# A change to a kernel

A Trainium2 kernel in Tile for eight cores. Each change is traced through the code before it is run; then its result is given, and at the end why.

## The inputs

From the reference program:

~~~python
D_MODEL = 1024
BATCH = 1
SEQ = 1024
DEPTH = 1
D_MIX = D_MODEL
HEAD_DIM = 128
GM_HEADS = 4
GM_WIDTH = GM_HEADS * HEAD_DIM
GM_CHUNK = 128
DN_HEADS = 4
DN_DK = 128
DN_DV = 128
DN_KEY = DN_HEADS * DN_DK
DN_VAL = DN_HEADS * DN_DV
DN_CHUNK = 64
CONV_W = 4
D_IN = 2 * GM_WIDTH + 2 * DN_KEY + 2 * DN_VAL + 2 * DN_HEADS
N_EXPERTS = 32
TOP_K = 4
D_FF = D_MODEL
SWIGLU_LIMIT = 7.0
SWIGLU_ALPHA = 1.702
MOE_BLOCK = 128
EPS = 1e-6
kernel_name = "hymba_gmlp_gdn_moe_layer"
_drawn_inputs = setup_float32
def setup_float32(seed: int = 0) -> dict:
    key = jax.random.key(0)
    ks = jax.random.split(key, 20)
    f32 = jnp.float32
    nrm = lambda k, shape, scale: jax.random.normal(k, shape, f32) * scale
    gain = lambda k, shape: 1.0 + 0.02 * jax.random.normal(k, shape, f32)
    dt = jnp.exp(jax.random.uniform(ks[8], (DEPTH, DN_HEADS), f32, np.log(1e-3), np.log(1e-1)))
    return {
        "x": nrm(ks[0], (BATCH, SEQ, D_MODEL), 1.0),
        "norm_mix_g": gain(ks[1], (DEPTH, D_MODEL)),
        "w_in": nrm(ks[2], (DEPTH, D_MODEL, D_IN), D_MODEL ** -0.5),
        "gm_norm_g": gain(ks[3], (DEPTH, GM_HEADS, HEAD_DIM)),
        "gm_ws": nrm(ks[4], (DEPTH, GM_HEADS, GM_CHUNK, GM_CHUNK), GM_CHUNK ** -0.5),
        "gm_bs": gain(ks[5], (DEPTH, GM_HEADS, GM_CHUNK)),
        "dn_conv_w": nrm(ks[6], (DEPTH, CONV_W, 3 * DN_KEY), CONV_W ** -0.5),
        "dn_a_log": jnp.log(jax.random.uniform(ks[7], (DEPTH, DN_HEADS), f32, 1.0, 16.0)),
        "dn_dt_bias": dt + jnp.log(-jnp.expm1(-dt)),
        "dn_norm_g": gain(ks[9], (DEPTH, DN_DV)),
        "w_out": nrm(ks[10], (DEPTH, D_MIX, D_MODEL), D_MIX ** -0.5),
        "norm_ffn_g": gain(ks[11], (DEPTH, D_MODEL)),
        "router_w": nrm(ks[12], (DEPTH, D_MODEL, N_EXPERTS), D_MODEL ** -0.5),
        "router_b": nrm(ks[13], (DEPTH, N_EXPERTS), 0.01),
        "exp_w_gu": nrm(ks[14], (DEPTH, N_EXPERTS, D_MODEL, 2 * D_FF), D_MODEL ** -0.5),
        "exp_b_gu": nrm(ks[15], (DEPTH, N_EXPERTS, 2 * D_FF), 0.01),
        "exp_w_down": nrm(ks[16], (DEPTH, N_EXPERTS, D_FF, D_MODEL), D_FF ** -0.5),
        "exp_b_down": nrm(ks[17], (DEPTH, N_EXPERTS, D_MODEL), 0.01),
        "final_norm_g": gain(ks[18], (D_MODEL,)),
    }
def setup_float32(seed=0):
    import zlib
    import numpy as np
    out = dict(_drawn_inputs(seed))
    spreads = {}
    factors = {'gm_norm_g': 2.924, 'exp_b_gu': 8.0, 'exp_b_down': 8.0, 'final_norm_g': 2.9}
    for name, (base, spread) in spreads.items():
        noise = np.random.default_rng([zlib.crc32(name.encode()), seed]).standard_normal(out[name].shape)
        drawn = base * np.exp(spread * noise) if base else spread * noise
        out[name] = __import__('jax').numpy.asarray(drawn.astype(out[name].dtype))
    for name, factor in factors.items():
        out[name] = (out[name] * factor).astype(out[name].dtype)
    return out
def setup_inputs():
    return {k: jnp.asarray(v).astype(jnp.bfloat16) for k, v in setup_float32(0).items()}
~~~

## The kernel

This version passes the check below. Parts that the changes do not touch are left out, as marked.

~~~python
import concourse.bass as bass
from concourse import mybir
from concourse.libnrt import PhysicalAddress, get_dma_mask_from_physical, logical_to_physical_core_id
F32 = mybir.dt.float32
BF = mybir.dt.bfloat16
U32 = mybir.dt.uint32
I32 = mybir.dt.int32
AF = mybir.ActivationFunctionType
OP = mybir.AluOpType
PSUM = bass.MemoryType.PSUM
GROUPS = [list(range(8))]
EPS = 1e-6
W = 256
NJ = W // 128
NEARLY = 5
NLATER = 3
TRASH = 1024
def input_shard_spec():
    ax = ("core_a", "core_b", "hbm")
    return {
        "exp_w_gu": (None, ax, None, None),
        "exp_b_gu": (None, ax, None),
        "exp_w_down": (None, ax, None, None),
    }
def kernel(tc, ins, outs):
    nc = tc.nc
    out = outs[0]
    V, A, G, T, S = nc.vector, nc.scalar, nc.gpsimd, nc.tensor, nc.sync
    pid = nc.partition_id()
    head = pid // 2
    half = pid % 2
    chunk = half * 4 + head
    hn_all = nc.dram_tensor("hn_all", [1024, 1024], BF)
    partial = [nc.dram_tensor(f"partial{n}", [1024 + 128, 512], BF) for n in range(2)]
    const_cm = tc.tile_pool(name="const", bufs=1)
    const = const_cm.__enter__()
    wpool_cm = tc.tile_pool(name="wexp", bufs=5)
    wpool = wpool_cm.__enter__()
    ps_cm = tc.tile_pool(name="ps", bufs=8, space=PSUM)
    psp = ps_cm.__enter__()
    def ps(shape, dt=F32):
        return psp.tile(shape, dt, name="psb", tag="psb")
    def cst(shape, dt, name):
        return const.tile(shape, dt, name=name, tag=name)
    tables = {"switch": None, "used": []}
    def nosync(first, then):
        tc.add_manual_dep(then.ins, first.ins.name,
                          mybir.DependencyInfo(mybir.DependencyClass.NoSync, mybir.DependencyReason.DATA),
                          reason="activation table")
    def table(name):
        sw = A.preload_act_table_set(name)
        for u in tables["used"]:
            nosync(u, sw)
        if tables["switch"] is not None:
            nosync(tables["switch"], sw)
        tables["switch"], tables["used"] = sw, []
    def act_fn(*args, **kw):
        r_ = A.activation(*args, **kw)
        nosync(tables["switch"], r_)
        tables["used"].append(r_)
        return r_
    def rsqrt(out_, in_, scale):
        p = out_.shape[0]
        act_fn(out_, in_, AF.Ln, bias=epsc[0:p, :], scale=scale)
        act_fn(out_, out_, AF.Exp, scale=-0.5)
    x = ins["x"]
    w3 = ins["w_in"][0].rearrange("(k p) c -> p k c", p=128)
    S1 = tc.tile_pool(name="s1", bufs=1)
    cur = [S1.__enter__()]
    def sb(shape, dt, name, tag=None):
        return cur[0].tile(shape, dt, name=name, tag=tag or name)
# ... lines 72 to 86 left out
    SE = tc.tile_pool(name="se", bufs=1, side="right")
# ... lines 88 to 91 left out
    rows = sb([32, 128], BF, "rows")
# ... lines 93 to 136 left out
    wexp = [[None] * 3 for _ in range(4)]
    def expert_part(n):
        e, i = n // 3, n % 3
        if i < 2:
            return ins["exp_w_gu"][0, e].rearrange("(k p) c -> p k c", p=128)[:, :, i * 1024:(i + 1) * 1024]
        return ins["exp_w_down"][0, e].rearrange("(k p) c -> p k c", p=128)
    def load_expert_part(n, pool, after=None):
        wtile = pool.tile([128, 8, 1024], BF, name="wexp", tag="wexp")
        if after is not None:
            G.tensor_copy(wtile[:, 0:8:4, 0:1], after)
        for k in range(0, 8, 4):
            S.dma_start(wtile[:, k:k + 4, :], expert_part(n)[:, k:k + 4, :])
        wexp[n // 3][n % 3] = wtile
# ... lines 150 to 156 left out
    id_bf = cst([128, 128], BF, "id_bf")
    G.affine_select(out=id_bf[:], in_=ones_bf[:], pattern=[[-1, 128]], compare_op=OP.is_equal,
                    fill=0.0, base=0, channel_multiplier=1)
# ... lines 160 to 165 left out
    G.affine_select(out=tri[:], in_=ones_f[:], pattern=[[1, 128]], compare_op=OP.is_ge, fill=0.0,
                    base=0, channel_multiplier=-1)
    G.affine_select(out=gtx[:], in_=ones_f[:], pattern=[[-1, 128]], compare_op=OP.is_ge, fill=0.0,
                    base=-1, channel_multiplier=1)
# ... lines 170 to 191 left out
        pt = ps([128, 4, 128], BF)
# ... lines 193 to 210 left out
        G.affine_select(out=v_, in_=v_, pattern=[[-2 * s_, nb], [0, 2 * s_]], compare_op=OP.is_ge, fill=0.0,
                        base=-s_, channel_multiplier=1)
        G.affine_select(out=v_, in_=v_, pattern=[[2 * s_, nb], [0, 2 * s_]], compare_op=OP.is_ge, fill=0.0,
                        base=2 * s_ - 1, channel_multiplier=-1)
        G.affine_select(out=v_, in_=v_, pattern=[[0, nb], [-1, 2 * s_]], compare_op=OP.is_ge, fill=0.0,
                        base=s_ - 1, channel_multiplier=0)
# ... lines 217 to 220 left out
    table("gelu_and_others")
    def project(i):
        pa = ps([128, 260])
        pb = ps([128, 256])
        for k in range(8):
            T.matmul(pa[:, 0:259], lhsT=wqkv[:, k, i, :], rhs=xT[:, k, 0:259], start=(k == 0), stop=(k == 7))
            T.matmul(pb[:], lhsT=wqkv[:, k, i, :], rhs=xT[:, k, 259:515], start=(k == 0), stop=(k == 7))
        A.activation(pre[:, i, 0:259], pa[:, 0:259], AF.Copy)
        V.tensor_copy(pre[:, i, 259:515], pb[:])
    def convolve(i):
        pc = ps([128, 512])
        for j in range(4):
            T.matmul(pc[:], lhsT=dg[:, i, j, :], rhs=pre[:, i, j:j + 512], start=(j == 0), stop=(j == 3))
        act_fn(th[:, i, :], pc[:], AF.Tanh)
        V.scalar_tensor_tensor(act[:, i, :], th[:, i, :], 1.0, pc[:], OP.add, OP.mult)
    zs = sb([128, 4, 128], F32, "zs")
    zt = sb([128, 4, 128], F32, "zt")
    def project_z(c):
        pz = ps([128, 130])
        for k in range(8):
            T.matmul(pz[:], lhsT=xT[:, k, 3 + c * 128:131 + c * 128], rhs=wz[:, k, :], start=(k == 0), stop=(k == 7))
        act_fn(zt[:, c, :], pz[:, 0:128], AF.Tanh, scale=0.5)
        V.scalar_tensor_tensor(zs[:, c, :], zt[:, c, :], 1.0, pz[:, 0:128], OP.add, OP.mult)
        V.tensor_copy(ab[:, c, :], pz[:, 128:130])
# ... lines 245 to 275 left out
    V.tensor_reduce(out=gss[:], in_=gsq[:].rearrange("p (h c) -> p h c", c=128), op=OP.add, axis=mybir.AxisListType.X)
# ... lines 277 to 286 left out
    V.tensor_tensor(wsT[:], pw[:], tri[:].unsqueeze(1).to_broadcast([128, 4, 128]), OP.mult)
    def gmlp_tail():
        pg = ps([128, 4, 128])
        for h in range(4):
            T.matmul(pg[:, h, :], lhsT=wsT[:, h, :], rhs=vn[:, h * 128:(h + 1) * 128], start=True, stop=True)
        mixa = sb([128, 4, 128], BF, "mixa")
        for h in range(4):
            V.scalar_tensor_tensor(mixa[:, h, :], pg[:, h, :], bs[:, h:h + 1], gu_[:, h * 128:(h + 1) * 128], OP.add, OP.mult)
        pm = ps([128, 4, 128], BF)
        for h in range(4):
            T.transpose(pm[:, h, :], mixa[:, h, :], id_bf[:])
        A.activation(mixT[:, 0:4, :], pm[:], AF.Copy)
# ... lines 299 to 302 left out
    bgu = cst([128, 64], F32, "bgu")
# ... lines 304 to 307 left out
    wpool2_cm = tc.tile_pool(name="wexp2", bufs=NLATER, reuse_waits="tile", side="right")
    wpool2 = wpool2_cm.__enter__()
    SG = tc.tile_pool(name="sg", bufs=1, reuse_waits="tile", side="right")
# ... lines 311 to 375 left out
    LT = sb([128, 4, 128], BF, "LT")
# ... lines 377 to 392 left out
    DD = [[sb([128, 2, 2, 128], BF, f"DD{g2}{i}") for i in range(2)] for g2 in range(2)]
# ... lines 394 to 422 left out
    Q = sb([128, 4, 128], BF, "Q")
    MT = sb([128, 4, 128], BF, "MT")
# ... lines 425 to 441 left out
    with tc.collective(replica_groups=GROUPS, shared_outs=[st_all[:]], sems=1) as cc:
        (recv,) = cc.sems
        inc = cc.remote_dma_broadcast_einops(st_all[:], st[:, 4, :], remote_sem=recv, repeat="R p f -> S p R f")
        cc.wait_inc(recv, inc, acquire=[st_all[:]])
    R = sb([128, 4, 128], BF, "R", "LT")
    po = ps([128, 4, 128])
# ... lines 448 to 474 left out
    with tc.collective(replica_groups=GROUPS, shared_outs=[rcv[:]], sems=1) as cc:
        (recv,) = cc.sems
        inc = cc.remote_dma_broadcast_einops(rcv[:], snd[:].rearrange("p c a f -> p (c a) f"), remote_sem=recv,
                                             rearrange="R p S f -> S p R f")
        cc.wait_inc(recv, inc, acquire=[rcv[:]])
    ph1 = [ps([128, 512]) for _ in range(2)]
    for n in range(2):
        for k in range(4):
            T.matmul(ph1[n][:], lhsT=mixT[:, k, :], rhs=wout[:, k, n * 512:(n + 1) * 512], start=(k == 0), stop=False)
    mixb = sb([128, 4, 128], BF, "mixb", "kb")
    V.tensor_copy(mixb[:].unsqueeze(2), rcv[:].rearrange("p (h a) f -> p h a f", a=2)[:, :, bass.ds(half, 1), :])
    zero = sb([128, 4, 128], BF, "zero", "wu")
    G.tensor_scalar(zero[:], mixb[:], 0.0, None, OP.mult)
    for n in range(2):
        S.dma_start(partial[n][:, :].rearrange("(c p) f -> p c f", p=128),
                    zero[:].rearrange("p h f -> p (h f)").unsqueeze(1).to_broadcast([128, 9, 512]))
    pm2 = ps([128, 4, 128], BF)
    for h in range(4):
        T.transpose(pm2[:, h, :], mixb[:, h, :], id_bf[:])
    V.tensor_copy(mixT[:, 4:8, :], pm2[:])
    h1 = cst([128, 1024], F32, "h1")
# ... lines 496 to 503 left out
        ns = slice(n * 512, (n + 1) * 512)
# ... lines 505 to 520 left out
    V.max(out=m8[:], in_=lg[:])
# ... lines 522 to 525 left out
    V.match_replace(out=rest[:], in_to_replace=m8[:], in_values=lg[:], imm_value=-3.0e38)
# ... lines 527 to 537 left out
    with tc.collective(replica_groups=GROUPS, shared_outs=[hn_all[:, :], g_all[:]], sems=2) as cc:
        r1, r2 = cc.sems
        i2 = cc.remote_dma_broadcast_einops(g_all[:], gate[:], remote_sem=r2, repeat="R p f -> S p R f")
        i1 = cc.remote_dma_broadcast_einops(hn_all[:, :], hn[:], remote_sem=r1, repeat="R p f -> S (R p) f")
        cc.wait_inc(r2, i2, acquire=[g_all[:]])
        cc.wait_inc(r1, i1, acquire=[hn_all[:, :]])
    pgt = ps([32, 128])
    T.transpose(pgt[:], gate[:], id_f[:])
    gT = cst([32, 128], BF, "gT")
    A.activation(gT[:], pgt[:], AF.Copy)
    SG.__exit__(None, None, None)
    S1.__exit__(None, None, None)
    def further_rounds():
        F1 = tc.tile_pool(name="over", bufs=1)
        fp = F1.__enter__()
        F2 = tc.tile_pool(name="over2", bufs=3)
        fq = F2.__enter__()
        def fb(shape, dt, name):
            return fp.tile(shape, dt, name="o_" + name, tag=name)
        V.tensor_scalar(nrf[:, 0, :], cnt[:], float(W), 1.0, OP.is_gt, OP.add)
        for r in range(2, 1024 // W):
            V.tensor_scalar(nrf[:, 1, :], cnt[:], float(W * r), None, OP.is_gt)
            V.tensor_tensor(nrf[:, 0, :], nrf[:, 0, :], nrf[:, 1, :], OP.add)
        V.tensor_copy(nri[:], nrf[:, 0, :])
        posc = fb([128, 8, 4], F32, "posc")
        V.tensor_copy(posc[:], posr[:])
        iox = fb([128, W], F32, "iox")
        G.iota(iox[:], pattern=[[1, W]], base=0, channel_multiplier=0, allow_small_or_imprecise_dtypes=True)
        r4 = fb([128, 8, 4, 4], BF, "r4")
        V.tensor_tensor(r4[:, :, :, 0], mk[:], pio[:].unsqueeze(2).to_broadcast([128, 8, 4]), OP.mult)
        V.tensor_tensor(r4[:, :, :, 1], mk[:], tio[:].unsqueeze(2).to_broadcast([128, 8, 4]), OP.mult)
        V.tensor_copy(r4[:, :, :, 2], mk[:])
        V.tensor_tensor(r4[:, :, :, 3], mk[:], gl[:], OP.mult)
        pe = fb([128, 8], F32, "pe")
        r4e = fb([128, 8, 4], BF, "r4e")
        be = fb([128, 16], F32, "be")
        Po = fb([128, 8, W], BF, "Po")
        slo = fb([128, NJ, 4], F32, "slo")
        ido = fb([128, 2, NJ], F32, "ido")
        idxo = fb([128, 2, NJ], I32, "idxo")
        tro = fb([128, NJ], F32, "tro")
        hgo = fb([128, NJ], F32, "hgo")
        XTo = fb([128, 8, W], BF, "XTo")
        HTo = fb([128, 8, W], BF, "HTo")
        yTo = fb([128, 8, W], BF, "yTo")
        go = fb([128, W], BF, "go")
        uo = fb([128, W], BF, "uo")
        so = fb([128, W], BF, "so")
        with tc.For_i(0, 4) as e:
            rounds = nc.values_load(nri[0:1, bass.ds(e, 1)], min_val=1, max_val=1024 // W)
            with tc.For_i(1, rounds) as _:
                V.tensor_scalar(posc[:, :, bass.ds(e, 1)], posc[:, :, bass.ds(e, 1)], -float(W), None, OP.add)
                V.tensor_copy(pe[:].unsqueeze(2), posc[:, :, bass.ds(e, 1)])
                V.tensor_copy(r4e[:].unsqueeze(2), r4[:, :, bass.ds(e, 1), :])
                V.tensor_copy(be[:], bgu[:, bass.ds(e * 16, 16)])
                pso = ps([128, NJ, 4])
                for t in range(8):
                    V.tensor_scalar(Po[:, t, :], iox[:], pe[:, t:t + 1], None, OP.is_equal)
                for j in range(NJ):
                    for t in range(8):
                        T.matmul(pso[:, j], lhsT=Po[:, t, j * 128:(j + 1) * 128], rhs=r4e[:, t, :], start=(t == 0), stop=(t == 7))
                V.tensor_copy(slo[:], pso[:])
                V.scalar_tensor_tensor(ido[:, 0, :], slo[:, :, 1], 128.0, slo[:, :, 0], OP.mult, OP.add)
                V.tensor_scalar(tro[:], slo[:, :, 2], -1.0, 1.0, OP.mult, OP.add)
                V.scalar_tensor_tensor(ido[:, 1, :], tro[:], pio_t[:], ido[:, 0, :], OP.mult, OP.add)
                V.tensor_copy(idxo[:], ido[:])
                V.tensor_scalar(hgo[:], slo[:, :, 3], 1.0 / 1.702, None, OP.mult)
                for j in range(NJ):
                    xg = fq.tile([128, 1024], BF, name="o_xg", tag="xg")
                    G.indirect_dma_start(out=xg[:], out_offset=None, in_=hn_all[:, :],
                                         in_offset=bass.IndirectOffsetOnAxis(ap=idxo[:, 0, j:j + 1].bitcast(U32), axis=0))
                    px = ps([128, 8, 128], BF)
                    for k in range(8):
                        T.transpose(px[:, k, :], xg[:, k * 128:(k + 1) * 128], id_bf[:])
                    V.tensor_copy(XTo[:, :, j * 128:(j + 1) * 128], px[:])
                for m in range(8):
                    pgu = ps([128, 2, W])
                    for i in range(2):
                        wt = fq.tile([128, 8, 1, 128], BF, name="o_wt", tag="wt")
                        S.dma_start(wt[:], ins["exp_w_gu"][0].rearrange("e (k p) c -> p k e c", p=128)[:, :, bass.ds(e, 1), i * 1024 + m * 128:i * 1024 + (m + 1) * 128])
                        for k in range(8):
                            T.matmul(pgu[:, i, :], lhsT=wt[:, k, 0, :], rhs=XTo[:, k, :], start=(k == 0), stop=(k == 7))
                    V.tensor_scalar(go[:], pgu[:, 0, :], be[:, m:m + 1], 7.0, OP.add, OP.min)
                    V.tensor_scalar(uo[:], pgu[:, 1, :], be[:, 8 + m:9 + m], 8.0, OP.add, OP.min)
                    act_fn(so[:], go[:], AF.Silu, scale=1.702)
                    V.scalar_tensor_tensor(HTo[:, m, :], uo[:], -6.0, so[:], OP.max, OP.mult)
                for m in range(8):
                    wt = fq.tile([128, 8, 1, 128], BF, name="o_wt", tag="wt")
                    S.dma_start(wt[:], ins["exp_w_down"][0].rearrange("e (k p) c -> p k e c", p=128)[:, :, bass.ds(e, 1), m * 128:(m + 1) * 128])
                    py = ps([128, W])
                    for k in range(8):
                        T.matmul(py[:], lhsT=wt[:, k, 0, :], rhs=HTo[:, k, :], start=(k == 0), stop=(k == 7))
                    A.activation(yTo[:, m, :], py[:], AF.Copy)
                for n in range(2):
                    for j in range(NJ):
                        pt = ps([128, 4, 128], BF)
                        for k in range(4):
                            T.transpose(pt[:, k, :], yTo[:, 4 * n + k, j * 128:(j + 1) * 128], id_bf[:])
                        yo = fq.tile([128, 512], BF, name="o_y", tag="y")
                        V.tensor_scalar(yo[:], pt[:].rearrange("p k f -> p (k f)"), hgo[:, j:j + 1], None, OP.mult)
                        G.indirect_dma_start(out=partial[n][:, :], out_offset=bass.IndirectOffsetOnAxis(ap=idxo[:, 1, j:j + 1].bitcast(U32), axis=0),
                                             in_=yo[:], in_offset=None, compute_op=OP.add)
        F2.__exit__(None, None, None)
        F1.__exit__(None, None, None)
    M0 = tc.tile_pool(name="route", bufs=1, reuse_waits="tile")
    mcur = [M0.__enter__()]
    def mb(shape, dt, name):
        return mcur[0].tile(shape, dt, name=name, tag=name)
    gl = mb([128, 8, 4], F32, "gl")
    V.tensor_copy(gl[:], g_all[:, :, bass.ds(pid * 4, 4)])
    iow = mb([128, 128], F32, "iow")
    G.iota(iow[:], pattern=[[1, 128]], base=0, channel_multiplier=0, allow_small_or_imprecise_dtypes=True)
    iow_b = mb([128, 128], BF, "iow_b")
    G.tensor_copy(iow_b[:], iow[:])
    pio = mb([128, 1], F32, "pio")
    G.iota(pio[:], pattern=[[0, 1]], base=0, channel_multiplier=1, allow_small_or_imprecise_dtypes=True)
    pio_t = mb([128, 1], F32, "pio_t")
    G.tensor_scalar(pio_t[:], pio[:], float(TRASH), None, OP.add)
    tio = mb([128, 8], F32, "tio")
    G.iota(tio[:], pattern=[[1, 8]], base=0, channel_multiplier=0, allow_small_or_imprecise_dtypes=True)
    ustr = mb([128, 128], BF, "ustr")
    G.affine_select(out=ustr[:], in_=ones_bf[:], pattern=[[1, 128]], compare_op=OP.is_ge, fill=0.0,
                    base=-1, channel_multiplier=-1)
    mk = mb([128, 8, 4], BF, "mk")
# ... lines 662 to 664 left out
    for t in range(7):
        T.matmul(ppos[:, t + 1:8, :], lhsT=ones_bf[:], rhs=mk[:, t:t + 1, :].to_broadcast([128, 7 - t, 4]),
                 start=False, stop=(t == 6))
    pcnt = ps([128, 4])
    for t in range(8):
        T.matmul(pcnt[:], lhsT=ones_bf[:], rhs=mk[:, t, :], start=(t == 0), stop=(t == 7))
    cn = mb([128, 4], F32, "cn")
    cni = mb([128, 4], I32, "cni")
    V.tensor_scalar(cn[:], pcnt[:], float(W), 1.0, OP.min, OP.max)
    V.tensor_copy(cni[:], cn[:])
    nj1 = mb([128, 8, 4], F32, "nj1")
    pos = mb([128, 8, 4], F32, "pos")
    V.tensor_scalar(nj1[:], ppos[:], 128.0, None, OP.is_ge)
    V.scalar_tensor_tensor(pos[:], nj1[:], -128.0, ppos[:], OP.mult, OP.add)
    RR = mb([128, 8, 4, NJ, 4], BF, "RR")
    rsel = mb([128, 8, 4, NJ], F32, "rsel")
    G.tensor_tensor(rsel[:, :, :, 1], nj1[:], mk[:], OP.mult)
    G.tensor_tensor(rsel[:, :, :, 0], mk[:], rsel[:, :, :, 1], OP.subtract)
    for j in range(NJ):
        G.tensor_tensor(RR[:, :, :, j, 0], rsel[:, :, :, j], pio[:].unsqueeze(2).to_broadcast([128, 8, 4]), OP.mult)
        G.tensor_tensor(RR[:, :, :, j, 1], rsel[:, :, :, j], tio[:].unsqueeze(2).to_broadcast([128, 8, 4]), OP.mult)
        G.tensor_copy(RR[:, :, :, j, 2], rsel[:, :, :, j])
        G.tensor_tensor(RR[:, :, :, j, 3], rsel[:, :, :, j], gl[:], OP.mult)
    nrf = mb([128, 4, 4], F32, "nrf")
    nri = mb([128, 4], I32, "nri")
    over = mb([128, 1], F32, "over")
    overi = mb([128, 1], I32, "overi")
    posr = mb([128, 8, 4], F32, "posr")
    cnt = mb([128, 4], F32, "cnt")
    V.tensor_copy(posr[:], ppos[:])
    V.tensor_copy(cnt[:], pcnt[:])
    V.tensor_reduce(out=over[:], in_=cnt[:], op=OP.max, axis=mybir.AxisListType.X)
    V.tensor_copy(overi[:], over[:])
    table("silu_and_others")
    most = nc.values_load(overi[0:1, 0:1], min_val=0, max_val=1024)
    with tc.If(most > W):
        further_rounds()
    M1 = tc.tile_pool(name="moe", bufs=1, reuse_waits="tile")
    mp = M1.__enter__()
    mcur[0] = mp
    M2 = tc.tile_pool(name="moe2", bufs=2, reuse_waits="tile")
    mp2 = M2.__enter__()
    P = mb([128, 8, 4, 128], BF, "P")
    sl = mb([128, 4, NJ, 4], F32, "sl")
    idf = mb([128, 4, NJ, 2], F32, "idf")
    idx = mb([128, 4, NJ, 2], I32, "idx")
    hg = mb([128, 4, NJ], F32, "hg")
    tr = mb([128, 4, NJ], F32, "tr")
    psl = ps([128, 4, NJ, 4])
    def route(e):
        for t in range(8):
            V.tensor_scalar(P[:, t, e, :], iow_b[:], pos[:, t, e:e + 1], None, OP.is_equal)
            T.matmul(psl[:, e], lhsT=P[:, t, e, :], rhs=RR[:, t, e], start=(t == 0), stop=(t == 7))
        V.tensor_copy(sl[:, e], psl[:, e])
        V.scalar_tensor_tensor(idf[:, e, :, 0], sl[:, e, :, 1], 128.0, sl[:, e, :, 0], OP.mult, OP.add)
        V.tensor_scalar(tr[:, e], sl[:, e, :, 2], -1.0, 1.0, OP.mult, OP.add)
        V.scalar_tensor_tensor(idf[:, e, :, 1], tr[:, e], pio_t[:], idf[:, e, :, 0], OP.mult, OP.add)
        V.tensor_copy(idx[:, e], idf[:, e])
        V.tensor_scalar(hg[:, e], sl[:, e, :, 3], 1.0 / 1.702, None, OP.mult)
    sh = lambda eng, ap, i: ap.shape_from_register(eng.shape_register(i))
    gb_ = [mb([128, W], BF, f"g_{i}") for i in range(3)]
    ub_ = [mb([128, W], BF, f"u_{i}") for i in range(3)]
    sb_ = [mb([128, W], BF, f"s_{i}") for i in range(3)]
    yT = mb([128, 8, W], BF, "yT")
    for i in range(3):
        for t_ in (gb_[i], ub_[i], sb_[i]):
            G.memset(t_[:], 0.0)
    G.memset(yT[:], 0.0)
    Xg, XT, HT = {}, {}, {}
    def gather(e):
        for j in range(NJ):
            Xg[e, j] = mp2.tile([128, 1024], BF, name="Xg", tag="Xg", bufs=4)
            G.indirect_dma_start(out=Xg[e, j][:], out_offset=None, in_=hn_all[:, :],
                                 in_offset=bass.IndirectOffsetOnAxis(ap=idx[:, e, j, 0:1].bitcast(U32), axis=0))
    def turn_in(e):
        XT[e] = mp2.tile([128, 8, W], BF, name="XT", tag="XT")
        for j in range(NJ):
            px = ps([128, 8, 128], BF)
            for k in range(8):
                T.transpose(px[:, k, :], Xg[e, j][:, k * 128:(k + 1) * 128], id_bf[:])
            V.tensor_copy(XT[e][:, 0:4, j * 128:(j + 1) * 128], px[:, 0:4, :])
            A.activation(XT[e][:, 4:8, j * 128:(j + 1) * 128], px[:, 4:8, :], AF.Copy)
    def gate_up(e, m):
        if m == 0:
# ... lines 749 to 751 left out
            HT[e] = mp2.tile([128, 8, W], BF, name="HT", tag="HT")
        pgu = ps([128, 2, W])
# ... lines 754 to 762 left out
        if m:
            product(e, m - 1)
    def product(e, m):
        V.tensor_tensor(HT[e][:, m, :], ub_[m % 3][:], sb_[m % 3][:], OP.mult)
    def down(e, m):
        py = ps([128, W])
        for k in range(8):
            T.matmul(sh(T, py[:], e), lhsT=wexp[e][2][:, k, m * 128:(m + 1) * 128], rhs=sh(T, HT[e][:, k, :], e),
                     start=(k == 0), stop=(k == 7))
        A.activation(sh(A, yT[:, m, :], e), sh(A, py[:], e), AF.Copy)
    def turn_out(e, n):
        for j in range(NJ):
            pt = ps([128, 4, 128], BF)
            for k in range(4):
                T.transpose(pt[:, k, :], yT[:, 4 * n + k, j * 128:(j + 1) * 128], id_bf[:])
            ysb = mp2.tile([128, 512], BF, name="ysb", tag="ysb", bufs=4)
            V.tensor_scalar(ysb[:], pt[:].rearrange("p k f -> p (k f)"), hg[:, e, j:j + 1], None, OP.mult)
            G.indirect_dma_start(out=partial[n][:, :], out_offset=bass.IndirectOffsetOnAxis(ap=idx[:, e, j, 1:2].bitcast(U32), axis=0),
                                 in_=ysb[:], in_offset=None, compute_op=OP.add)
    route(0)
    gather(0)
    route(1)
    gather(1)
    turn_in(0)
    for e in range(4):
# ... lines 788 to 804 left out
        if e == 3:
            pieces = wpool.tile([128, 2, 8, 512], BF, name="pieces", tag="wexp")
            done = tc.collective(replica_groups=GROUPS, shared_outs=[pieces[:]], sems=2)
            cc = done.__enter__()
        for m in range(8):
            down(e, m)
            if e == 3 and m in (5, 7):
                n = m // 7
                turn_out(e, n)
                inc = cc.remote_dma_broadcast_einops(pieces[:, n], partial[n][0:1024, :], remote_sem=cc.sems[n],
                                                     rearrange="R (S p) f -> S p R f")
                cc.wait_inc(cc.sems[n], inc, acquire=[pieces[:, n]])
    done.__exit__(None, None, None)
    f_all = wpool.tile([128, 8, 1024], BF, name="wexp", tag="wexp")
    V.memset(f_all[:], 0.0)
    h2 = mb([128, 1024], F32, "h2")
    h2g = mb([128, 1024], F32, "h2g")
    fs2 = mb([128, 2], F32, "fs2")
    fss = mb([128, 1], F32, "fss")
    fsq = mb([128, 2, 512], F32, "fsq")
    fo = mb([128, 1024], BF, "fo")
    table("natural_log_exp_and_others")
    for n in range(2):
        ns = slice(n * 512, (n + 1) * 512)
        pf = ps([128, 512])
        T.matmul(pf[:], lhsT=gT[:], rhs=bds[:, ns], start=True, stop=False)
        for r in range(8):
            T.matmul(pf[:], lhsT=id_bf[:], rhs=pieces[:, n, r, :], start=False, stop=(r == 7))
        V.tensor_tensor(h2[:, ns], h1[:, ns], pf[:], OP.add)
        A.activation(fsq[:, n, :], h2[:, ns], AF.Square, accum_out=fs2[:, n:n + 1])
        V.tensor_tensor(h2g[:, ns], h2[:, ns], fing[:, ns], OP.mult)
    V.tensor_tensor(fss[:], fs2[:, 0:1], fs2[:, 1:2], OP.add)
    rsqrt(fss[:], fss[:], 1.0 / 1024)
    V.tensor_scalar(fo[:, 0:512], h2g[:, 0:512], fss[:], None, OP.mult)
    A.activation(fo[:, 512:1024], h2g[:, 512:1024], AF.Copy, scale=fss[:])
    with tc.collective(replica_groups=GROUPS, shared_outs=[f_all[:]], sems=1) as cc:
        (recv,) = cc.sems
        for arm in tc.SwitchCoreId([mybir.EngineType.Pool]):
            rank = arm.logical % 8
            phys = [logical_to_physical_core_id(arm.logical - rank + r, arm.node_id_4, trn_type="TRN2") for r in range(8)]
            to = PhysicalAddress.from_phys(phys[0], node_id=arm.node_id_4)
            mask = get_dma_mask_from_physical(arm.pa.phys, phys[0])
            cc.remote_dma(f_all[:, rank, :], fo[:], remote_sem=recv, pid=to.pnc, routing_id=to.rid, dma_engine_mask=mask)
            if rank == 0:
                inc = sum(bin(get_dma_mask_from_physical(p, phys[0])).count("1") for p in phys)
                cc.wait_inc(recv, inc, acquire=[f_all[:]])
    for a in range(2):
        for h in range(4):
            S.dma_start(out[0, (a * 4 + h) * 128:(a * 4 + h + 1) * 128, :], f_all[:, 2 * h + a, :])
    M2.__exit__(None, None, None)
    M1.__exit__(None, None, None)
    M0.__exit__(None, None, None)
    wpool2_cm.__exit__(None, None, None)
    ps_cm.__exit__(None, None, None)
    wpool_cm.__exit__(None, None, None)
    const_cm.__exit__(None, None, None)
~~~

## The check

Each version is built for the chip and then run in the instruction-level simulator with its race detector on. The run must end, and the outputs must be finite and agree with the reference within bounds. A version can fail by a data race, a semaphore race, a deadlock, NaN or inf, wrong values, a read of memory that it has not written, or a refusal by the build. The simulator fills memory that was never written with NaN and refuses most reads of bytes that still belong to an earlier tile. Tile gives a tile its slot at its first write; tiles of one tag take their slots in the order in which the code first writes them, while other ready work may be reordered; a deadlock over slots is found when the kernel is built.

## Change 1, to the kernel above

~~~diff
--- before.py
+++ after.py
@@ -31,7 +31,7 @@
     half = pid % 2
     chunk = half * 4 + head
     hn_all = nc.dram_tensor("hn_all", [1024, 1024], BF)
-    partial = [nc.dram_tensor(f"partial{n}", [1024 + 128, 512], BF) for n in range(2)]
+    partial = [nc.dram_tensor(f"partial{n}", [1024 + 256, 512], BF) for n in range(2)]
     const_cm = tc.tile_pool(name="const", bufs=1)
     const = const_cm.__enter__()
     wpool_cm = tc.tile_pool(name="wexp", bufs=5)
@@ -487,7 +487,7 @@
     G.tensor_scalar(zero[:], mixb[:], 0.0, None, OP.mult)
     for n in range(2):
         S.dma_start(partial[n][:, :].rearrange("(c p) f -> p c f", p=128),
-                    zero[:].rearrange("p h f -> p (h f)").unsqueeze(1).to_broadcast([128, 9, 512]))
+                    zero[:].rearrange("p h f -> p (h f)").unsqueeze(1).to_broadcast([128, 10, 512]))
     pm2 = ps([128, 4, 128], BF)
     for h in range(4):
         T.transpose(pm2[:, h, :], mixb[:, h, :], id_bf[:])
@@ -547,98 +547,6 @@
     A.activation(gT[:], pgt[:], AF.Copy)
     SG.__exit__(None, None, None)
     S1.__exit__(None, None, None)
-    def further_rounds():
-        F1 = tc.tile_pool(name="over", bufs=1)
-        fp = F1.__enter__()
-        F2 = tc.tile_pool(name="over2", bufs=3)
-        fq = F2.__enter__()
-        def fb(shape, dt, name):
-            return fp.tile(shape, dt, name="o_" + name, tag=name)
-        V.tensor_scalar(nrf[:, 0, :], cnt[:], float(W), 1.0, OP.is_gt, OP.add)
-        for r in range(2, 1024 // W):
-            V.tensor_scalar(nrf[:, 1, :], cnt[:], float(W * r), None, OP.is_gt)
-            V.tensor_tensor(nrf[:, 0, :], nrf[:, 0, :], nrf[:, 1, :], OP.add)
-        V.tensor_copy(nri[:], nrf[:, 0, :])
-        posc = fb([128, 8, 4], F32, "posc")
-        V.tensor_copy(posc[:], posr[:])
-        iox = fb([128, W], F32, "iox")
-        G.iota(iox[:], pattern=[[1, W]], base=0, channel_multiplier=0, allow_small_or_imprecise_dtypes=True)
-        r4 = fb([128, 8, 4, 4], BF, "r4")
-        V.tensor_tensor(r4[:, :, :, 0], mk[:], pio[:].unsqueeze(2).to_broadcast([128, 8, 4]), OP.mult)
-        V.tensor_tensor(r4[:, :, :, 1], mk[:], tio[:].unsqueeze(2).to_broadcast([128, 8, 4]), OP.mult)
-        V.tensor_copy(r4[:, :, :, 2], mk[:])
-        V.tensor_tensor(r4[:, :, :, 3], mk[:], gl[:], OP.mult)
-        pe = fb([128, 8], F32, "pe")
-        r4e = fb([128, 8, 4], BF, "r4e")
-        be = fb([128, 16], F32, "be")
-        Po = fb([128, 8, W], BF, "Po")
-        slo = fb([128, NJ, 4], F32, "slo")
-        ido = fb([128, 2, NJ], F32, "ido")
-        idxo = fb([128, 2, NJ], I32, "idxo")
-        tro = fb([128, NJ], F32, "tro")
-        hgo = fb([128, NJ], F32, "hgo")
-        XTo = fb([128, 8, W], BF, "XTo")
-        HTo = fb([128, 8, W], BF, "HTo")
-        yTo = fb([128, 8, W], BF, "yTo")
-        go = fb([128, W], BF, "go")
-        uo = fb([128, W], BF, "uo")
-        so = fb([128, W], BF, "so")
-        with tc.For_i(0, 4) as e:
-            rounds = nc.values_load(nri[0:1, bass.ds(e, 1)], min_val=1, max_val=1024 // W)
-            with tc.For_i(1, rounds) as _:
-                V.tensor_scalar(posc[:, :, bass.ds(e, 1)], posc[:, :, bass.ds(e, 1)], -float(W), None, OP.add)
-                V.tensor_copy(pe[:].unsqueeze(2), posc[:, :, bass.ds(e, 1)])
-                V.tensor_copy(r4e[:].unsqueeze(2), r4[:, :, bass.ds(e, 1), :])
-                V.tensor_copy(be[:], bgu[:, bass.ds(e * 16, 16)])
-                pso = ps([128, NJ, 4])
-                for t in range(8):
-                    V.tensor_scalar(Po[:, t, :], iox[:], pe[:, t:t + 1], None, OP.is_equal)
-                for j in range(NJ):
-                    for t in range(8):
-                        T.matmul(pso[:, j], lhsT=Po[:, t, j * 128:(j + 1) * 128], rhs=r4e[:, t, :], start=(t == 0), stop=(t == 7))
-                V.tensor_copy(slo[:], pso[:])
-                V.scalar_tensor_tensor(ido[:, 0, :], slo[:, :, 1], 128.0, slo[:, :, 0], OP.mult, OP.add)
-                V.tensor_scalar(tro[:], slo[:, :, 2], -1.0, 1.0, OP.mult, OP.add)
-                V.scalar_tensor_tensor(ido[:, 1, :], tro[:], pio_t[:], ido[:, 0, :], OP.mult, OP.add)
-                V.tensor_copy(idxo[:], ido[:])
-                V.tensor_scalar(hgo[:], slo[:, :, 3], 1.0 / 1.702, None, OP.mult)
-                for j in range(NJ):
-                    xg = fq.tile([128, 1024], BF, name="o_xg", tag="xg")
-                    G.indirect_dma_start(out=xg[:], out_offset=None, in_=hn_all[:, :],
-                                         in_offset=bass.IndirectOffsetOnAxis(ap=idxo[:, 0, j:j + 1].bitcast(U32), axis=0))
-                    px = ps([128, 8, 128], BF)
-                    for k in range(8):
-                        T.transpose(px[:, k, :], xg[:, k * 128:(k + 1) * 128], id_bf[:])
-                    V.tensor_copy(XTo[:, :, j * 128:(j + 1) * 128], px[:])
-                for m in range(8):
-                    pgu = ps([128, 2, W])
-                    for i in range(2):
-                        wt = fq.tile([128, 8, 1, 128], BF, name="o_wt", tag="wt")
-                        S.dma_start(wt[:], ins["exp_w_gu"][0].rearrange("e (k p) c -> p k e c", p=128)[:, :, bass.ds(e, 1), i * 1024 + m * 128:i * 1024 + (m + 1) * 128])
-                        for k in range(8):
-                            T.matmul(pgu[:, i, :], lhsT=wt[:, k, 0, :], rhs=XTo[:, k, :], start=(k == 0), stop=(k == 7))
-                    V.tensor_scalar(go[:], pgu[:, 0, :], be[:, m:m + 1], 7.0, OP.add, OP.min)
-                    V.tensor_scalar(uo[:], pgu[:, 1, :], be[:, 8 + m:9 + m], 8.0, OP.add, OP.min)
-                    act_fn(so[:], go[:], AF.Silu, scale=1.702)
-                    V.scalar_tensor_tensor(HTo[:, m, :], uo[:], -6.0, so[:], OP.max, OP.mult)
-                for m in range(8):
-                    wt = fq.tile([128, 8, 1, 128], BF, name="o_wt", tag="wt")
-                    S.dma_start(wt[:], ins["exp_w_down"][0].rearrange("e (k p) c -> p k e c", p=128)[:, :, bass.ds(e, 1), m * 128:(m + 1) * 128])
-                    py = ps([128, W])
-                    for k in range(8):
-                        T.matmul(py[:], lhsT=wt[:, k, 0, :], rhs=HTo[:, k, :], start=(k == 0), stop=(k == 7))
-                    A.activation(yTo[:, m, :], py[:], AF.Copy)
-                for n in range(2):
-                    for j in range(NJ):
-                        pt = ps([128, 4, 128], BF)
-                        for k in range(4):
-                            T.transpose(pt[:, k, :], yTo[:, 4 * n + k, j * 128:(j + 1) * 128], id_bf[:])
-                        yo = fq.tile([128, 512], BF, name="o_y", tag="y")
-                        V.tensor_scalar(yo[:], pt[:].rearrange("p k f -> p (k f)"), hgo[:, j:j + 1], None, OP.mult)
-                        G.indirect_dma_start(out=partial[n][:, :], out_offset=bass.IndirectOffsetOnAxis(ap=idxo[:, 1, j:j + 1].bitcast(U32), axis=0),
-                                             in_=yo[:], in_offset=None, compute_op=OP.add)
-        F2.__exit__(None, None, None)
-        F1.__exit__(None, None, None)
     M0 = tc.tile_pool(name="route", bufs=1, reuse_waits="tile")
     mcur = [M0.__enter__()]
     def mb(shape, dt, name):
@@ -651,8 +559,9 @@
     G.tensor_copy(iow_b[:], iow[:])
     pio = mb([128, 1], F32, "pio")
     G.iota(pio[:], pattern=[[0, 1]], base=0, channel_multiplier=1, allow_small_or_imprecise_dtypes=True)
-    pio_t = mb([128, 1], F32, "pio_t")
-    G.tensor_scalar(pio_t[:], pio[:], float(TRASH), None, OP.add)
+    pio_t = mb([128, NJ], F32, "pio_t")
+    for j in range(NJ):
+        G.tensor_scalar(pio_t[:, j:j + 1], pio[:], float(TRASH + 128 * j), None, OP.add)
     tio = mb([128, 8], F32, "tio")
     G.iota(tio[:], pattern=[[1, 8]], base=0, channel_multiplier=0, allow_small_or_imprecise_dtypes=True)
     ustr = mb([128, 128], BF, "ustr")
@@ -668,10 +577,6 @@
     pcnt = ps([128, 4])
     for t in range(8):
         T.matmul(pcnt[:], lhsT=ones_bf[:], rhs=mk[:, t, :], start=(t == 0), stop=(t == 7))
-    cn = mb([128, 4], F32, "cn")
-    cni = mb([128, 4], I32, "cni")
-    V.tensor_scalar(cn[:], pcnt[:], float(W), 1.0, OP.min, OP.max)
-    V.tensor_copy(cni[:], cn[:])
     nj1 = mb([128, 8, 4], F32, "nj1")
     pos = mb([128, 8, 4], F32, "pos")
     V.tensor_scalar(nj1[:], ppos[:], 128.0, None, OP.is_ge)
@@ -685,20 +590,10 @@
         G.tensor_tensor(RR[:, :, :, j, 1], rsel[:, :, :, j], tio[:].unsqueeze(2).to_broadcast([128, 8, 4]), OP.mult)
         G.tensor_copy(RR[:, :, :, j, 2], rsel[:, :, :, j])
         G.tensor_tensor(RR[:, :, :, j, 3], rsel[:, :, :, j], gl[:], OP.mult)
-    nrf = mb([128, 4, 4], F32, "nrf")
-    nri = mb([128, 4], I32, "nri")
-    over = mb([128, 1], F32, "over")
-    overi = mb([128, 1], I32, "overi")
+    cnt = mb([128, 4], F32, "cnt")
+    V.tensor_copy(cnt[:], pcnt[:])
     posr = mb([128, 8, 4], F32, "posr")
-    cnt = mb([128, 4], F32, "cnt")
     V.tensor_copy(posr[:], ppos[:])
-    V.tensor_copy(cnt[:], pcnt[:])
-    V.tensor_reduce(out=over[:], in_=cnt[:], op=OP.max, axis=mybir.AxisListType.X)
-    V.tensor_copy(overi[:], over[:])
-    table("silu_and_others")
-    most = nc.values_load(overi[0:1, 0:1], min_val=0, max_val=1024)
-    with tc.If(most > W):
-        further_rounds()
     M1 = tc.tile_pool(name="moe", bufs=1, reuse_waits="tile")
     mp = M1.__enter__()
     mcur[0] = mp
@@ -710,17 +605,18 @@
     idx = mb([128, 4, NJ, 2], I32, "idx")
     hg = mb([128, 4, NJ], F32, "hg")
     tr = mb([128, 4, NJ], F32, "tr")
-    psl = ps([128, 4, NJ, 4])
     def route(e):
+        psl = ps([128, NJ, 4])
         for t in range(8):
             V.tensor_scalar(P[:, t, e, :], iow_b[:], pos[:, t, e:e + 1], None, OP.is_equal)
-            T.matmul(psl[:, e], lhsT=P[:, t, e, :], rhs=RR[:, t, e], start=(t == 0), stop=(t == 7))
-        V.tensor_copy(sl[:, e], psl[:, e])
+            T.matmul(psl[:], lhsT=P[:, t, e, :], rhs=RR[:, t, e], start=(t == 0), stop=(t == 7))
+        V.tensor_copy(sl[:, e], psl[:])
         V.scalar_tensor_tensor(idf[:, e, :, 0], sl[:, e, :, 1], 128.0, sl[:, e, :, 0], OP.mult, OP.add)
         V.tensor_scalar(tr[:, e], sl[:, e, :, 2], -1.0, 1.0, OP.mult, OP.add)
-        V.scalar_tensor_tensor(idf[:, e, :, 1], tr[:, e], pio_t[:], idf[:, e, :, 0], OP.mult, OP.add)
+        V.tensor_tensor(tr[:, e], tr[:, e], pio_t[:], OP.mult)
+        V.tensor_tensor(idf[:, e, :, 1], tr[:, e], idf[:, e, :, 0], OP.add)
         V.tensor_copy(idx[:, e], idf[:, e])
-        V.tensor_scalar(hg[:, e], sl[:, e, :, 3], 1.0 / 1.702, None, OP.mult)
+        return V.tensor_scalar(hg[:, e], sl[:, e, :, 3], 1.0 / 1.702, None, OP.mult)
     sh = lambda eng, ap, i: ap.shape_from_register(eng.shape_register(i))
     gb_ = [mb([128, W], BF, f"g_{i}") for i in range(3)]
     ub_ = [mb([128, W], BF, f"u_{i}") for i in range(3)]
@@ -730,6 +626,7 @@
         for t_ in (gb_[i], ub_[i], sb_[i]):
             G.memset(t_[:], 0.0)
     G.memset(yT[:], 0.0)
+    table("silu_and_others")
     Xg, XT, HT = {}, {}, {}
     def gather(e):
         for j in range(NJ):
@@ -777,12 +674,112 @@
                 T.transpose(pt[:, k, :], yT[:, 4 * n + k, j * 128:(j + 1) * 128], id_bf[:])
             ysb = mp2.tile([128, 512], BF, name="ysb", tag="ysb", bufs=4)
             V.tensor_scalar(ysb[:], pt[:].rearrange("p k f -> p (k f)"), hg[:, e, j:j + 1], None, OP.mult)
-            G.indirect_dma_start(out=partial[n][:, :], out_offset=bass.IndirectOffsetOnAxis(ap=idx[:, e, j, 1:2].bitcast(U32), axis=0),
-                                 in_=ysb[:], in_offset=None, compute_op=OP.add)
+            sc_ = G.indirect_dma_start(out=partial[n][:, :], out_offset=bass.IndirectOffsetOnAxis(ap=idx[:, e, j, 1:2].bitcast(U32), axis=0),
+                                       in_=ysb[:], in_offset=None, compute_op=OP.add)
+            if j:
+                tc.declare_no_dep(sc_.ins, first.ins, reason="distinct rows")
+            first = sc_
+    def further_rounds():
+        F1 = tc.tile_pool(name="over", bufs=1)
+        fp = F1.__enter__()
+        F2 = tc.tile_pool(name="over2", bufs=2)
+        fq = F2.__enter__()
+        def fb(shape, dt, name):
+            return fp.tile(shape, dt, name="o_" + name, tag=name)
+        nrf = fb([128, 2, 4], F32, "nrf")
+        nri = fb([128, 4], I32, "nri")
+        V.tensor_scalar(nrf[:, 0, :], cnt[:], float(W), 1.0, OP.is_gt, OP.add)
+        for r in range(2, 1024 // W):
+            V.tensor_scalar(nrf[:, 1, :], cnt[:], float(W * r), None, OP.is_gt)
+            V.tensor_tensor(nrf[:, 0, :], nrf[:, 0, :], nrf[:, 1, :], OP.add)
+        V.tensor_copy(nri[:], nrf[:, 0, :])
+        r4 = fb([128, 8, 4, 4], BF, "r4")
+        V.tensor_tensor(r4[:, :, :, 0], mk[:], pio[:].unsqueeze(2).to_broadcast([128, 8, 4]), OP.mult)
+        V.tensor_tensor(r4[:, :, :, 1], mk[:], tio[:].unsqueeze(2).to_broadcast([128, 8, 4]), OP.mult)
+        V.tensor_copy(r4[:, :, :, 2], mk[:])
+        V.tensor_tensor(r4[:, :, :, 3], mk[:], gl[:], OP.mult)
+        pe = fb([128, NJ, 8], F32, "pe")
+        r4e = fb([128, 8, 4], BF, "r4e")
+        be = fb([128, 16], F32, "be")
+        slo = fb([128, NJ, 4], F32, "slo")
+        ido = fb([128, 2, NJ], F32, "ido")
+        idxo = fb([128, 2, NJ], I32, "idxo")
+        tro = fb([128, NJ], F32, "tro")
+        hgo = fb([128, NJ], F32, "hgo")
+        XTo = mp2.tile([128, 8, 256], BF, name="XT", tag="XT")
+        HTo = mp2.tile([128, 8, 256], BF, name="HT", tag="HT")
+        go, uo, so = gb_[0], ub_[0], sb_[0]
+        with tc.For_i(0, 4) as e:
+            rounds = nc.values_load(nri[0:1, bass.ds(e, 1)], min_val=1, max_val=1024 // W)
+            with tc.For_i(1, rounds) as _:
+                V.tensor_scalar(posr[:, :, bass.ds(e, 1)], posr[:, :, bass.ds(e, 1)], -float(W), None, OP.add)
+                for j in range(NJ):
+                    V.tensor_scalar(pe[:, j, :].unsqueeze(2), posr[:, :, bass.ds(e, 1)], -128.0 * j, None, OP.add)
+                V.tensor_copy(r4e[:].unsqueeze(2), r4[:, :, bass.ds(e, 1), :])
+                V.tensor_copy(be[:], bgu[:, bass.ds(e * 16, 16)])
+                for j in range(NJ):
+                    pso = ps([128, 4])
+                    for t in range(8):
+                        V.tensor_scalar(P[:, t, 2 + j, :], iow_b[:], pe[:, j, t:t + 1], None, OP.is_equal)
+                        T.matmul(pso[:], lhsT=P[:, t, 2 + j, :], rhs=r4e[:, t, :], start=(t == 0), stop=(t == 7))
+                    V.tensor_copy(slo[:, j, :], pso[:])
+                V.scalar_tensor_tensor(ido[:, 0, :], slo[:, :, 1], 128.0, slo[:, :, 0], OP.mult, OP.add)
+                V.tensor_scalar(tro[:], slo[:, :, 2], -1.0, 1.0, OP.mult, OP.add)
+                V.tensor_tensor(tro[:], tro[:], pio_t[:, 0:NJ], OP.mult)
+                V.tensor_tensor(ido[:, 1, :], tro[:], ido[:, 0, :], OP.add)
+                V.tensor_copy(idxo[:], ido[:])
+                V.tensor_scalar(hgo[:], slo[:, :, 3], 1.0 / 1.702, None, OP.mult)
+                for j in range(NJ):
+                    xg = fq.tile([128, 1024], BF, name="o_xg", tag="xg")
+                    G.indirect_dma_start(out=xg[:], out_offset=None, in_=hn_all[:, :],
+                                         in_offset=bass.IndirectOffsetOnAxis(ap=idxo[:, 0, j:j + 1].bitcast(U32), axis=0))
+                    px = ps([128, 8, 128], BF)
+                    for k in range(8):
+                        T.transpose(px[:, k, :], xg[:, k * 128:(k + 1) * 128], id_bf[:])
+                    V.tensor_copy(XTo[:, :, j * 128:(j + 1) * 128], px[:])
+                with tc.For_i(0, 8) as m:
+                    pgu = ps([128, 2, W])
+                    for i in range(2):
+                        wt = fq.tile([128, 8, 1, 128], BF, name="o_wt", tag="wt")
+                        S.dma_start(wt[:], ins["exp_w_gu"][0].rearrange("e (k p) c -> p k e c", p=128)[:, :, bass.ds(e, 1), bass.ds(m * 128 + i * 1024, 128)])
+                        for k in range(8):
+                            T.matmul(pgu[:, i, :], lhsT=wt[:, k, 0, :], rhs=XTo[:, k, 0:W], start=(k == 0), stop=(k == 7))
+                    V.tensor_scalar(go[:, 0:W], pgu[:, 0, :], be[:, bass.ds(m, 1)], 7.0, OP.add, OP.min)
+                    V.tensor_scalar(uo[:, 0:W], pgu[:, 1, :], be[:, bass.ds(m + 8, 1)], 8.0, OP.add, OP.min)
+                    act_fn(so[:, 0:W], go[:, 0:W], AF.Silu, scale=1.702)
+                    V.scalar_tensor_tensor(HTo[:, bass.ds(m, 1), 0:W].rearrange("p a f -> p (a f)"), uo[:, 0:W], -6.0, so[:, 0:W], OP.max, OP.mult)
+                with tc.For_i(0, 8) as m:
+                    wt = fq.tile([128, 8, 1, 128], BF, name="o_wt", tag="wt")
+                    S.dma_start(wt[:], ins["exp_w_down"][0].rearrange("e (k p) c -> p k e c", p=128)[:, :, bass.ds(e, 1), bass.ds(m * 128, 128)])
+                    py = ps([128, W])
+                    for k in range(8):
+                        T.matmul(py[:], lhsT=wt[:, k, 0, :], rhs=HTo[:, k, 0:W], start=(k == 0), stop=(k == 7))
+                    A.activation(yT[:, bass.ds(m, 1), 0:W].rearrange("p a f -> p (a f)"), py[:], AF.Copy)
+                for n in range(2):
+                    for j in range(NJ):
+                        pt = ps([128, 4, 128], BF)
+                        for k in range(4):
+                            T.transpose(pt[:, k, :], yT[:, 4 * n + k, j * 128:(j + 1) * 128], id_bf[:])
+                        yo = fq.tile([128, 512], BF, name="o_y", tag="y")
+                        V.tensor_scalar(yo[:], pt[:].rearrange("p k f -> p (k f)"), hgo[:, j:j + 1], None, OP.mult)
+                        G.indirect_dma_start(out=partial[n][:, :], out_offset=bass.IndirectOffsetOnAxis(ap=idxo[:, 1, j:j + 1].bitcast(U32), axis=0),
+                                             in_=yo[:], in_offset=None, compute_op=OP.add)
+        F2.__exit__(None, None, None)
+        F1.__exit__(None, None, None)
     route(0)
     gather(0)
-    route(1)
+    last = route(1)
     gather(1)
+    over = mb([128, 1], F32, "over")
+    overi = mb([128, 1], I32, "overi")
+    V.tensor_reduce(out=over[:], in_=cnt[:], op=OP.max, axis=mybir.AxisListType.X)
+    nosync(last, V.tensor_copy(overi[:], over[:]))
+    most = nc.values_load(overi[0:1, 0:1], min_val=0, max_val=1024)
+    with tc.If(most > W):
+        further_rounds()
+    cni = mb([128, 4], I32, "cni")
+    V.tensor_scalar(cnt[:], cnt[:], float(W), 1.0, OP.min, OP.max)
+    V.tensor_copy(cni[:], cnt[:])
     turn_in(0)
     for e in range(4):
         for m in range(8):
@@ -817,11 +814,11 @@
     done.__exit__(None, None, None)
     f_all = wpool.tile([128, 8, 1024], BF, name="wexp", tag="wexp")
     V.memset(f_all[:], 0.0)
-    h2 = mb([128, 1024], F32, "h2")
-    h2g = mb([128, 1024], F32, "h2g")
+    fin = wpool.tile([128, 4096], F32, name="fin", tag="wexp")
+    h2, h2g, fsq = fin[:, 0:1024], fin[:, 1024:2048], fin[:, 2048:3072].rearrange("p (n f) -> p n f", n=2)
     fs2 = mb([128, 2], F32, "fs2")
+    fbias = mb([128, 1], F32, "fbias")
     fss = mb([128, 1], F32, "fss")
-    fsq = mb([128, 2, 512], F32, "fsq")
     fo = mb([128, 1024], BF, "fo")
     table("natural_log_exp_and_others")
     for n in range(2):
@@ -833,24 +830,32 @@
         V.tensor_tensor(h2[:, ns], h1[:, ns], pf[:], OP.add)
         A.activation(fsq[:, n, :], h2[:, ns], AF.Square, accum_out=fs2[:, n:n + 1])
         V.tensor_tensor(h2g[:, ns], h2[:, ns], fing[:, ns], OP.mult)
-    V.tensor_tensor(fss[:], fs2[:, 0:1], fs2[:, 1:2], OP.add)
-    rsqrt(fss[:], fss[:], 1.0 / 1024)
-    V.tensor_scalar(fo[:, 0:512], h2g[:, 0:512], fss[:], None, OP.mult)
-    A.activation(fo[:, 512:1024], h2g[:, 512:1024], AF.Copy, scale=fss[:])
-    with tc.collective(replica_groups=GROUPS, shared_outs=[f_all[:]], sems=1) as cc:
-        (recv,) = cc.sems
+        if n == 0:
+            V.tensor_scalar(fbias[:], fs2[:, 0:1], 1.0 / 1024, EPS, OP.mult, OP.add)
+    act_fn(fss[:], fs2[:, 1:2], AF.Ln, bias=fbias[:], scale=1.0 / 1024)
+    act_fn(fss[:], fss[:], AF.Exp, scale=-0.5)
+    for n in range(2):
+        o = n * 512
+        V.tensor_scalar(fo[:, o:o + 256], h2g[:, o:o + 256], fss[:], None, OP.mult)
+        A.activation(fo[:, o + 256:o + 512], h2g[:, o + 256:o + 512], AF.Copy, scale=fss[:])
+    with tc.collective(replica_groups=GROUPS, shared_outs=[f_all[:]], sems=2) as cc:
         for arm in tc.SwitchCoreId([mybir.EngineType.Pool]):
             rank = arm.logical % 8
             phys = [logical_to_physical_core_id(arm.logical - rank + r, arm.node_id_4, trn_type="TRN2") for r in range(8)]
             to = PhysicalAddress.from_phys(phys[0], node_id=arm.node_id_4)
             mask = get_dma_mask_from_physical(arm.pa.phys, phys[0])
-            cc.remote_dma(f_all[:, rank, :], fo[:], remote_sem=recv, pid=to.pnc, routing_id=to.rid, dma_engine_mask=mask)
+            for n in range(2):
+                ns = slice(n * 512, (n + 1) * 512)
+                cc.remote_dma(f_all[:, rank, ns], fo[:, ns], remote_sem=cc.sems[n], pid=to.pnc, routing_id=to.rid, dma_engine_mask=mask)
             if rank == 0:
                 inc = sum(bin(get_dma_mask_from_physical(p, phys[0])).count("1") for p in phys)
-                cc.wait_inc(recv, inc, acquire=[f_all[:]])
-    for a in range(2):
-        for h in range(4):
-            S.dma_start(out[0, (a * 4 + h) * 128:(a * 4 + h + 1) * 128, :], f_all[:, 2 * h + a, :])
+                for n in range(2):
+                    cc.wait_inc(cc.sems[n], inc, acquire=[f_all[:, :, n * 512:(n + 1) * 512]])
+    for n in range(2):
+        ns = slice(n * 512, (n + 1) * 512)
+        for a in range(2):
+            S.dma_start(out[0, a * 512:(a + 1) * 512, ns].rearrange("(h p) f -> p h f", p=128),
+                        f_all[:].rearrange("p (h a) f -> p h a f", a=2)[:, :, a, ns])
     M2.__exit__(None, None, None)
     M1.__exit__(None, None, None)
     M0.__exit__(None, None, None)
~~~

### Trace

1. The diff in order.
   - `partial[n]` grows to 1280 rows, and its zeroing repeats 10 times.
   - The old `further_rounds` goes.
   - `pio_t` becomes [128, NJ].
   - `cn`/`cni`, `nrf`/`nri` and the early `If` go. `cnt` and `posr` stay in `route`.
   - `psl` becomes one "psb" tile per `route` call, and `route` returns its last instruction.
   - `table("silu_and_others")` moves before `gather`.
   - `turn_out` drops the dependency between its two scatters.
   - A new `further_rounds` borrows `P`, `gb_`, `ub_`, `sb_`, `yT` and the tags XT and HT. The `If` moves after `gather(1)`.
   - `cni` comes from a clamp of `cnt` in place.
   - `h2`, `h2g` and `fsq` become slices of `fin`, tag "wexp".
   - `fbias` carries the first half of the norm sum.
   - The final gather uses two semaphores and halves of 512 columns, and four output DMAs replace eight.

2. Zeroing and trash rows. 10 × 128 = 1280 rows, which is the new tensor. Column j of `pio_t` is p + 1024 + 128j: j=0 gives 1024..1151 and j=1 gives 1152..1279. The largest index, 1279, is inside. An empty slot has `sl[..,2]`=0, so `tr`=1 and the index is its own trash row plus 0. A filled slot has `tr`=0 and index 128·tile + partition. `tr[:, e]` and `pio_t[:]` are both [128, 2] in SBUF. Each `pio_t` column is written by G before V reads it, and Tile sees that dependency.

3. Can the two scatters of one `turn_out` meet in a row? For j=0 `first` is set; at j=1 it is bound before use. Real rows of one expert are distinct tokens, since a position below 128 goes to j=0 and one from 128 to 255 to j=1. Trash rows are separated by step 2. The Trainium skill (DMA: Bandwidth & Descriptors) says an accumulate reads its destination and writes it later with nothing holding the bytes, so disjointness is required here, and it holds.

4. Does dropping that edge leave the next expert's scatter unordered with the older j=0 scatter? "ysb" has 4 slots and each expert uses four: n0j0, n0j1, n1j0, n1j1. Expert 1's n0j0 write needs one of these four slots freed, likely that of expert 0's n0j0, and then V waits for that scatter to finish reading. A finished scatter is known by its completion semaphore, which covers its writes too. The n0j1 tile of expert 1 is written under the same arrangement.

5. The broadcast of `partial[n][0:1024, :]` at e=3 has no such slot wait on the j=0 scatter. It needs both scatters. The call `tc.declare_no_dep(sc_.ins, first.ins, ...)` names only the pair j=1/j=0, and the read has its own overlap with each writer. Whether the history keeps j=0 beside j=1 is the builder's affair and not printed. As written, only one edge is removed; this remains the main uncertainty.

6. `route`. `psl[:]` is [128, 2, 4] and `RR[:, t, e]` is [128, 2, 4]. Start is at t=0 and stop at t=7, in a bank of its own: 32 of 2048 bytes. The copy to `sl[:, e]` has the same shape and frees the slot. Holding no bank throughout lowers PSUM pressure.

7. Counts. `cnt` is written from `pcnt`, read by `tensor_reduce` and inside the `If`, and only then clamped to [1, 256] into `cni`. `gate_up` is partly left out, but runs later, after `cni` exists. `nosync(last, ...)` places the copy behind the `hg` write of `route(1)` on V. `route(1)` reads nothing of `over`, so no cycle arises.

8. Borrowed buffers in `further_rounds`. `P[:, t, 2 + j, :]` uses planes 2 and 3, which experts 2 and 3 rewrite at every t before reading. `gb_[0]`, `ub_[0]`, `sb_[0]` and `yT` were memset and are left finite. Columns past a later count hold finite leftovers, and `hg` is 0 there with a trash row as target. `posr` is lowered by 256 per round and offset by −128j, so position 256 matches 0 of `iow_b` at j=0 and 384 matches 0 at j=1. No later printed line reads `posr`.

9. XTo and HTo take slots from XT and HT, which have 2 each. XT[0] comes next in the other slot, and XT[1] may wait for XTo's release at the end of the `If`. Nothing in the `If` waits for XT[0], so no cycle is seen. The Xg slots, 4, are filled by two gathers before it; `o_xg` has another tag, `xg`.

10. New operands there: `be[:, bass.ds(m, 1)]` is a [128, 1] pointer scalar at a register-held offset, and the outputs `HTo[:, bass.ds(m, 1), 0:W]` and `yT[:, bass.ds(m, 1), 0:W]` have register offsets too. The outputs and the scalar stay in SBUF and on partition 0. The Trainium skill (SBUF) mentions start addresses held in a register, without refusing them for scalars. Building still has to accept the scalar form, a second uncertainty. The `DVE` op has one SBUF scalar and a PSUM input, which does not break the one-PSUM-tensor rule.

11. Space. `over2` holds 2 × (2048 + 2048 + 1024) = 10240 bytes and `over` holds small tiles. The old `h2`, `h2g` and `fsq` took 12288 bytes from `moe` and are gone. The total cannot be formed, but growth is about nil.

12. `fin`: 4096 × 4 = 16384 bytes, equal to the 8 × 1024 × 2 slot. Live at the end are `pieces`, `f_all` and `fin`, three of five slots. Weights are released by `down(3, 7)`, which waits on none of them. `h2`, `h2g` and `fsq` cover columns 0..3071, and 3072..4095 is never read.

13. Norm. `fbias` = fs2[:,0]/1024 + 1e-6, after the first Square's accumulator. Ln sees fs2[:,1]/1024 + `fbias`, the same mean plus EPS, then Exp at −0.5. The `fo` quarters [0,256), [256,512), [512,768), [768,1024) are all written.

14. Final gather. Each sender sends one DMA per half, with semaphore n raised by its mask's bit count; rank 0 waits the sum over 8 on each semaphore, and no semaphore serves two halves. Acquired slices are columns [0,512) and [512,1024), together all of `f_all`. Output row a·512 + h·128 + p reads plane 2h + a, as before. Other ranks read zeros from the memset.

15. `act_fn` for Silu still follows the switch, which now precedes the `If`; no Ln or Exp stands in between.

16. Weighing: no certain fault was met. The riskiest new access is the broadcast of `partial[n]` behind two unordered scatters. It is closed by the call naming only that pair if the history keeps j=0 beside j=1, while the trash columns `TRASH + 128 * j` make the pair disjoint. A race there ranks first if the history drops j=0, then a refusal of the register-offset scalar. The forecast is a pass.

Verdict before the run: it passes the check (chance of passing: 74 in 100).

### Result

The version passed the check.

## Why change 1 passed

A near version deadlocked:

~~~text
concourse.bass_interp.DeadlockException: Deadlock detected!
Tile wexp_1786 (needed by I-1787, InstDMACopy from kernel.py::148) is waiting for a slot of tag 'wexp' (without tag= or offset=, a tile's tag is its name) of pool 'wexp' (bufs=5); all of that tag's slots are held by wexp_181, wexp_184, wexp_187, wexp_190, wexp_193.
Tile psb_1324 (needed by I-1251, BassTileConditionalBlock from kernel.py::778) is waiting for a slot of tag 'psb' (without tag= or offset=, a tile's tag is its name) of pool 'ps' (bufs=8); only 1 of that tag's slots is held (by psb_1149), but this control-flow block can't start until as many are free as its body uses.
[cut]
~~~

From that version to this one:

~~~diff
--- before.py
+++ after.py
@@ -606,10 +606,10 @@
     hg = mb([128, 4, NJ], F32, "hg")
     tr = mb([128, 4, NJ], F32, "tr")
-    psl = ps([128, 4, NJ, 4])
     def route(e):
+        psl = ps([128, NJ, 4])
         for t in range(8):
             V.tensor_scalar(P[:, t, e, :], iow_b[:], pos[:, t, e:e + 1], None, OP.is_equal)
-            T.matmul(psl[:, e], lhsT=P[:, t, e, :], rhs=RR[:, t, e], start=(t == 0), stop=(t == 7))
-        V.tensor_copy(sl[:, e], psl[:, e])
+            T.matmul(psl[:], lhsT=P[:, t, e, :], rhs=RR[:, t, e], start=(t == 0), stop=(t == 7))
+        V.tensor_copy(sl[:, e], psl[:])
         V.scalar_tensor_tensor(idf[:, e, :, 0], sl[:, e, :, 1], 128.0, sl[:, e, :, 0], OP.mult, OP.add)
         V.tensor_scalar(tr[:, e], sl[:, e, :, 2], -1.0, 1.0, OP.mult, OP.add)
~~~

The change moves the `If` to after `gather(1)`, so its body, which takes many "psb" banks, can start only when enough slots of that tag are free. The line that keeps this right is `psl = ps([128, NJ, 4])` inside `def route(e):`. Each call writes its own bank, and `V.tensor_copy(sl[:, e], psl[:])` is its only reader, so the banks of `route(0)` and `route(1)` are free before the block.

The near version kept `psl = ps([128, 4, NJ, 4])` outside `route`. One tile served all four experts. `turn_out` reads `hg` and `idx` of experts 2 and 3, which only `route` writes, so `route(2)` and `route(3)` must be called from left-out lines that run after the `If`, and that tile stays held past it. The message fits: `psb_1324`, needed by the conditional block, waits although only `psb_1149` holds one of the 8 slots, because the block "can't start until as many are free as its body uses". Seven free slots are not enough, so the body needs all 8. The release waits for accessors after the block, and the block waits for the release. The message does not name `psl`, but the two versions differ in that tile alone and the deadlock goes with it, so `psb_1149` is `psl`. The "wexp" line, with five slots held, likely follows from the stalled block. The rule comes from the message. The build stopped there, so nothing reached a chip.

The earlier kernel kept the long-lived `psl` safely because its `If` stood before that tile's first write.

The trace in hindsight. The forecast was right, but the deciding place got only half a line: step 6, "Holding no bank throughout lowers PSUM pressure", without the block's demand for free slots. Step 9 weighed the `If` against the tags XT, HT and Xg and left out "psb".

Step 16 says "two unordered scatters. It is closed by the call naming only that pair"; the real risk was the bank held across the `If`.

Step 4, "V waits for that scatter to finish reading", rests the order of two experts' scatters on slot reuse; the passing run does not show which wait gives that order. Step 7 rested partly on left-out `gate_up`. The result settles for this checker step 5's doubt over the broadcast and step 10's doubt whether the build accepts the register-offset scalar. The `If` body runs only where a count exceeds 256, and nothing printed shows that it ran, so the pass does not confirm the values of step 8.

To carry over. When a conditional block moves later in a Tile kernel, list the PSUM tiles first written before it and last used after it, and check that the remaining slots of that tag cover what its body uses (at most `bufs`) at the block's start.
